# A change to a kernel

A Trainium2 kernel in Tile. Each change is traced through the code before it is run; then its result is given, and at the end why.

## The inputs

From the reference program:

~~~python
D_MODEL = 1024
BATCH = 1
SEQ = 512
DEPTH = 2
PLE_DIM = 256
N_EVEN = (DEPTH + 1) // 2
N_ODD = DEPTH // 2
A_WIDTH = D_MODEL // 2
A_GROUPS = 4
A_GROUP_DIM = A_WIDTH // A_GROUPS
A_CHUNK = 128
B_HEADS = 4
B_HEAD_DIM = (D_MODEL // 2) // B_HEADS
B_WIDTH = B_HEADS * B_HEAD_DIM
B_CONV = 4
B_CHUNK = 64
C_HEADS = 8
C_HEAD_DIM = D_MODEL // (2 * C_HEADS)
C_VALUE_DIM = 2 * C_HEAD_DIM
Q_BLOCK = 128
D_FF = 4 * D_MODEL
EVEN_IN = 2 * A_WIDTH + 4 * B_WIDTH + 2 * B_HEADS
NORM_EPS = 1e-6
RES_SCALE = 0.5
CHUNK = 64
CONV_DIM = D_MODEL // 2
CONV_WIDTH = 3
HG_HEADS = 4
HG_DK = 128
HG_DV = (D_MODEL // 2) // HG_HEADS
HG_FDIM = HG_HEADS * HG_DK
HG_WIDTH = HG_HEADS * HG_DV
SB_HEADS = 16
SB_HEAD_DIM = D_MODEL // SB_HEADS
SB_WIDTH = SB_HEADS * SB_HEAD_DIM
D_FF_2 = 4 * D_MODEL
N_EVEN_2 = (DEPTH + 1) // 2
N_ODD_2 = DEPTH // 2
AB_IN = 3 * CONV_DIM + 2 * HG_FDIM + 2 * HG_WIDTH
AB_MIX = CONV_DIM + HG_WIDTH
EPS = 1e-6
_drawn_inputs = setup_inputs
def setup_inputs(seed=0):
    out = dict(first_inputs(seed))
    for name, value in second_inputs(seed + 1).items():
        if name != "x":
            out[name + "_2"] = value
    return out
def setup_inputs(seed=0):
    import zlib
    import numpy as np
    out = dict(_drawn_inputs(seed))
    spreads = {}
    factors = {'gmlp_v_gain': 3.249,
     'attn_q_gain': 2.854,
     'attn_k_gain': 3.046,
     'ln_ple': 4.688,
     'norm_mix_2': 6.713,
     'norm_mlp_2': 46.01,
     'hg_norm_2': 200.0,
     'lb_logits_2': 8.0,
     'q_norm_2': 200.0,
     'k_norm_2': 200.0,
     'w_qkv_2': 8.0,
     'w_out_c_2': 8.0}
    for name, (base, spread) in spreads.items():
        noise = np.random.default_rng([zlib.crc32(name.encode()), seed]).standard_normal(out[name].shape)
        drawn = base * np.exp(spread * noise) if base else spread * noise
        out[name] = __import__('jax').numpy.asarray(drawn.astype(out[name].dtype))
    for name, factor in factors.items():
        out[name] = (out[name] * factor).astype(out[name].dtype)
    return out
~~~

## The kernel

This version passes the check below. Parts that the changes do not touch are left out, as marked.

~~~python
import math
from contextlib import ExitStack
import numpy as np
import concourse.bass as bass
import concourse.tile as tile
from concourse import mybir
from concourse._compat import with_exitstack
F32 = mybir.dt.float32
F32R = mybir.dt.float32r
AF = mybir.ActivationFunctionType
ALU = mybir.AluOpType
MUL, ADD, SUB, MAX, MIN = ALU.mult, ALU.add, ALU.subtract, ALU.max, ALU.min
EPS = 1e-6
LAM_INIT = 0.8 - 0.6 * math.exp(-0.3 * 1)
COLS = {}
SB_BUFS = dict(x=16, ga=12, gb=8, gc=12, gd=4, s=8, n=2, raw=3, wh=3, wl=3, e=7, pre=2, acc=1, rb=1, h=8, sm=16)
PS_BUFS = dict(mm=2, pa=2, pb=2, po=1, pc=1)
HV = (slice(0, 256), slice(256, 512))
FULL = slice(0, 512)
SETS = {AF.Exp: "natural_log_exp_and_others", AF.Ln: "natural_log_exp_and_others", AF.Silu: "silu_and_others",
        AF.Gelu_apprx_tanh: "gelu_apprx_tanh_and_others", AF.Sigmoid: "sigmoid_and_others"}
def _col_layout():
    off = 0
    for name, n in [
        ("ln_mix_e", 8), ("ln_mlp", 16), ("ln_ple", 16), ("ln_mix_o", 8), ("gdn_conv", 48),
        ("gdn_out_gain", 1), ("attn_q_gain", 1), ("attn_k_gain", 1), ("attn_sub_gain", 1),
        ("norm_mix_2", 16), ("norm_mlp_2", 16), ("ada_b_2", 96), ("conv_w_2", 12), ("hg_norm_2", 4),
        ("lb_logits_2", 12), ("gmlp_v_gain", 4), ("q_norm_2", 1), ("k_norm_2", 1),
    ]:
        COLS[name] = (off, n)
        off += n
    return off
NCOLS = _col_layout()
def _consts():
# ... lines 35 to 40 left out
    w16 = f((cc >= 112) & (cc < 128)) * np.ones((128, 1), np.float32)
    base = np.concatenate([ident, ones, w16], 1)
    same = lambda n: (p // n) == (c // n)
    u64 = f(same(64) & (p <= c))
    e64 = f(same(64))
    mneg = np.where(same(64) & (p <= c), 0.0, -1e30).astype(np.float32)
    m8 = f(same(8) & (p != c))
    o16 = f(same(16) & ~same(8))
# ... lines 49 to 52 left out
    dist = p - (c4 - 384)
    nd = np.where(dist >= 0, -dist, -1e30).astype(np.float32)
    t4 = np.arange(512)[None, :]
    scan0 = f(t4 % 128 != 0) * np.ones((128, 1), np.float32)
    scan1 = f(t4 != 127) * np.ones((128, 1), np.float32)
    lm = [f(same(2 * q) & ((p // q) % 2 == 0) & ((c // q) % 2 == 1)) for q in (16, 8, 4, 2, 1)] + [ident]
    s0 = np.concatenate([scan0] + lm, 1)
    return dict(cbase=base, cl0=l0, cdt=nd, cscan=scan1, cs0=s0)
def _pack(a):
    o = {}
# ... lines 63 to 99 left out
    ws = a["w_qkv_2"][0]
    o["wq_s"] = tm(ws[:, :2048])
    o["wv_s"] = tm(ws[:, 2048:])
    o["wo_s"] = hm(a["w_out_c_2"][0])
# ... lines 104 to 110 left out
    two = lambda v: np.tile(v.reshape(64), 2).reshape(128, 1)
    cols = np.zeros((128, NCOLS), np.float32)
    def put(name, v):
        off, n = COLS[name]
        assert v.shape == (128, n), (name, v.shape)
        cols[:, off:off + n] = v
# ... lines 117 to 126 left out
class Net:
    def __init__(self, ctx, tc, I, out, taps=None):
        self.tc, self.nc, self.I, self.out = tc, tc.nc, I, out
        self.taps = taps or {}
        self.sb = ctx.enter_context(tc.tile_pool(name="sb", bufs=1))
        self.ps = ctx.enter_context(tc.tile_pool(name="ps", bufs=1, space=bass.MemoryType.PSUM))
        self.n = 0
        self.ada_todo, self.pre, self.sqs = [], [], {}
        self.set, self.load, self.users = None, None, []
    def t(self, tag, shape=(128, 512), dt=F32, bufs=None):
        self.n += 1
        return self.sb.tile(list(shape), dt, tag=tag, name=f"{tag}_{self.n}", bufs=bufs or SB_BUFS.get(tag, 1))
    def small(self, w):
        return self.t("sm", (128, 32))[:, 0:w]
    def pt(self, tag):
        self.n += 1
        return self.ps.tile([128, 512], F32, tag=tag, name=f"{tag}_{self.n}", bufs=PS_BUFS[tag])
    def tap(self, name, ap):
        if name in self.taps:
            self.nc.sync.dma_start(self.taps[name], ap)
    def col(self, name, i=0, n=1):
        off, _ = COLS[name]
        return self.cols[:, off + i:off + i + n]
    def act(self, out, in_, func, table=None, **kw):
        nc, tc = self.nc, self.tc
        name = table or SETS.get(func)
        if name is None:
            return nc.scalar.activation(out, in_, func, **kw)
        order = lambda a, b: tc.add_manual_dep(
            a.ins, b.ins.name, mybir.DependencyInfo(mybir.DependencyClass.NoSync, mybir.DependencyReason.DATA),
            reason="table sets in order")
        if name != self.set:
            self.set, old = name, self.users
            self.load = nc.scalar.preload_act_table_set(name)
            for i in old:
                order(self.load, i)
            self.users = []
        i = nc.scalar.activation(out, in_, func, **kw)
        order(i, self.load)
        self.users.append(i)
        return i
    def split(self, src, H, L, scale=None, bias=None):
        nc = self.nc
        if bias is not None:
            nc.scalar.activation(H, src, AF.Identity, bias=bias)
            nc.vector.scalar_tensor_tensor(L, src, bias, H.bitcast(F32), ADD, SUB)
        elif scale is not None:
            nc.scalar.activation(H, src, AF.Copy, scale=scale)
            nc.vector.scalar_tensor_tensor(L, src, scale, H.bitcast(F32), MUL, SUB)
        else:
            nc.scalar.activation(H, src, AF.Copy)
            nc.vector.tensor_tensor(L, src, H.bitcast(F32), SUB)
    def fetch(self, ap, c):
        raw = self.t("raw", (128, 1024))
        self.nc.sync.dma_start(raw[:], ap[:, c * 1024:(c + 1) * 1024])
        return raw
    def weights(self, ap):
        nc = self.nc
        r = []
        for c in range(2):
            raw = self.pre.pop(0) if self.pre else self.fetch(ap, c)
            H = self.t("wh", (128, 1024), F32R)
            L = self.t("wl", (128, 1024), F32R)
            self.split(raw[:], H[:], L[:])
            r.append((H, L))
        return r
    def mm3(self, ps, wH, wL, xH, xL, first, last):
        nc = self.nc
        nc.tensor.matmul(ps, wH, xH, start=first, stop=False)
        nc.tensor.matmul(ps, wH, xL, start=False, stop=False)
        nc.tensor.matmul(ps, wL, xH, start=False, stop=last)
    def all(self, it):
        for _ in it:
            pass
    def proj_fm(self, *a):
        self.all(self.fm_steps(*a))
    def proj_tm(self, *a):
        self.all(self.tm_steps(*a))
    def residual(self, *a):
        self.all(self.res_steps(*a))
    def pair_of_blocks(self, w, X, cut=None):
        ps = [None, None]
        if cut is None:
            order = [(k, c, FULL) for c in range(2) for k in range(8)]
        elif cut == "w":
            order = [(k, c, FULL) for k in range(8) for c in range(2)]
        elif cut == "k":
            order = [(k, c, hv) for hv in HV for k in range(8) for c in range(2)]
        else:
            order = [(k, c, hv) for hv in HV for c in range(2) for k in range(8)]
        for k, c, hv in order:
            if ps[c] is None:
                ps[c] = self.pt("mm")
            s = slice(k * 128, (k + 1) * 128)
            self.mm3(ps[c][:, hv], w[c][0][:, s], w[c][1][:, s], X[k][0][:, hv], X[k][1][:, hv], k == 0, k == 7)
            if k == 7 and (cut == "c" or hv is not HV[0]):
                yield c, ps[c], hv if cut == "c" else FULL
    def fm_steps(self, X, wd, groups, consume, first=False, tail=False):
        for g in groups:
            w = self.weights(self.I[wd][0, g])
            cut = first if first and g == groups[0] else "c" if tail and g == groups[-1] else None
            for c, ps, hv in self.pair_of_blocks(w, X, cut):
                if tail:
                    consume(2 * g + c, ps, hv)
                else:
                    consume(2 * g + c, ps)
                yield
    def tm_steps(self, X, wd, g, consume):
        nc = self.nc
        w = self.weights(self.I[wd][g])
        for pair in range(2):
            ps, o = self.pt("mm"), {}
            for i in range(2):
                tb = 2 * pair + i
                q = slice(tb * 128, (tb + 1) * 128)
                o[tb] = ps[:, i * 256:(i + 1) * 256]
                for k in range(8):
                    H, L = w[k // 4]
                    s = slice((k % 4) * 256, (k % 4 + 1) * 256)
                    xH, xL = X[k][0][:, q], X[k][1][:, q]
                    nc.tensor.matmul(o[tb], xH, H[:, s], start=k == 0, stop=False)
                    nc.tensor.matmul(o[tb], xH, L[:, s], start=False, stop=False)
                    nc.tensor.matmul(o[tb], xL, H[:, s], start=False, stop=k == 7)
            for tb in o:
                consume(tb, o[tb])
            yield
    def rsqrt_small(self, x, n):
        nc = self.nc
        y = self.small(n)
        self.act(y[:], x, AF.Ln)
        self.act(y[:], y[:], AF.Exp, scale=-0.5)
        return self.newton(x, y[:], self.small(n))
    def newton(self, x, y, t):
        nc = self.nc
        nc.vector.tensor_tensor(t[:], y, y, MUL)
        nc.vector.scalar_tensor_tensor(t[:], t[:], -0.5, x, MUL, MUL)
        nc.vector.scalar_tensor_tensor(y, t[:], 1.5, y, ADD, MUL)
        return y
    def st_add(self, j, hv=FULL):
        nc = self.nc
        if hv.start == 0:
            self.sqs[j] = self.t("acc" if j == 0 else "n")
        sq = self.sqs[j]
        nc.scalar.activation(sq[:, hv], self.h[j][:, hv], AF.Square)
        if j == 0:
            self.acc = sq
        else:
            (nc.gpsimd if j < 6 else nc.vector).tensor_tensor(self.acc[:, hv], self.acc[:, hv], sq[:, hv], ADD)
    def st_half(self, i):
        nc = self.nc
        if i == 0:
            self.stat, self.spread = self.pt("pc"), self.pt("po")
            self.sx, self.sr = self.small(4), self.small(4)
        c = slice(2 * i, 2 * i + 2)
        for tb in (2 * i, 2 * i + 1):
            mk = nc.tensor.matmul(self.stat[:, tb:tb + 1], self.acc[:, tb * 128:(tb + 1) * 128], self.ones[:, 0:1], start=True, stop=True)
        if "MARKS" in globals() and i == 0:
            MARKS.append((self.stage, mk.ins.name if hasattr(mk, "ins") else mk.name))
        nc.vector.tensor_scalar(self.sx[:, c], self.stat[:, c], 1.0 / 1024, EPS, MUL, ADD)
        nc.gpsimd.tensor_tensor(self.sr[:, c], self.sx[:, c], self.half[:, 0:2], ALU.pow)
        for tb in (2 * i, 2 * i + 1):
            nc.tensor.matmul(self.spread[:, tb * 128:(tb + 1) * 128], self.sr[:, tb:tb + 1].broadcast_to([128, 128]), self.ident[:], start=True, stop=True)
    def st_end(self, square=False):
        rB = self.t("rb")
        for i in range(2):
            self.st_half(i)
            self.nc.scalar.activation(rB[:, HV[i]], self.spread[:, HV[i]], AF.Square if square else AF.Copy)
        return rB, self.sr
    def x_deferred(self, name, i0=0):
        X = [(self.t("x", dt=F32R), self.t("x", dt=F32R)) for k in range(8)]
        for k in range(8):
            self.split(self.h[k][:], X[k][0][:], X[k][1][:], scale=self.col(name, i0 + k))
        return X
    def x_modulated(self, gcol, scol):
        nc = self.nc
        X = [(self.t("x", dt=F32R), self.t("x", dt=F32R)) for k in range(8)]
        for i in range(2):
            self.st_half(i)
            for k in range(8):
                tmp = self.t("s")[:, 0:256]
                nc.vector.scalar_tensor_tensor(tmp, self.h[k][:, HV[i]], gcol[:, k:k + 1], self.spread[:, HV[i]], MUL, MUL)
                self.split(tmp, X[k][0][:, HV[i]], X[k][1][:, HV[i]], bias=scol[:, k:k + 1])
        return X
    def x_plain(self, src, tag="x"):
        H, L = self.t(tag, dt=F32R), self.t(tag, dt=F32R)
        self.split(src, H[:], L[:])
        return (H, L)
    def mlp(self, X, w1, w2, rr=None, gate=None, final=False):
        nc = self.nc
        for half in range(2):
            hid = []
            for g in range(8):
                w = self.weights(self.I[w1][0, half * 8 + g])
                for _, ps, _ in self.pair_of_blocks(w, X, "k" if gate is not None and half == 0 and g == 0 else None):
# ... lines 321 to 324 left out
                    i = len(hid)
                    hH = self.t("ga" if i < 6 else "gb" if i < 10 else "gc", dt=F32R)
                    hL = self.t("ga" if i < 6 else "gb" if i < 10 else "gc", dt=F32R)
                    self.split(q[:], hH[:], hL[:])
                    hid.append((hH, hL))
                self.ada_step(8)
            for g in range(4):
# ... lines 332 to 334 left out
                def finish(c, hv):
# ... lines 336 to 339 left out
                    else:
                        m = self.t("s")[:, hv]
                        nc.vector.tensor_tensor(m, p, rr[:, hv], MUL)
                        (nc.vector if half else nc.gpsimd).tensor_tensor(h, h, m, ADD)
                    if half == 1:
                        if final:
# ... lines 346 to 348 left out
                for kt in range(2):
                    w = self.weights(self.I[w2][half * 2 + kt, g])
                    for hv in parts:
                        for c in range(2):
                            H, L = w[c]
# ... lines 354 to 360 left out
    def mlp1(self, l):
        rr, _ = self.st_end(square=True)
        X = self.x_deferred("ln_mlp", 8 * l)
        if l == 0:
            self.ada_begin()
        self.mlp(X, f"w1_{l}", f"w2_{l}", rr=rr)
    def ple(self, l):
        nc = self.nc
        praw = self.t("raw", (128, 1024))
        nc.sync.dma_start(praw[:], self.I["pT"][l])
        pH, pL = self.t("wh", (128, 1024), F32R), self.t("wl", (128, 1024), F32R)
# ... lines 372 to 374 left out
        for j in range(8):
# ... lines 376 to 380 left out
            pp.append(self.t("gb"))
            nc.scalar.activation(pp[j][:], ps[:], AF.Copy)
        rB, _ = self.st_end()
        X = self.x_deferred("ln_ple", 8 * l)
        def consume(j, ps, hv):
            g, h = self.t("s")[:, hv], self.h[j][:, hv]
            nc.vector.tensor_tensor(g, ps[:, hv], rB[:, hv], MUL)
            self.act(g, g, AF.Sigmoid)
            (nc.vector if j >= 6 else nc.gpsimd).tensor_tensor(g, pp[j][:, hv], g, MUL)
            nc.vector.tensor_tensor(h, h, g, ADD)
            self.st_add(j, hv)
        self.proj_fm(X, f"wg_{l}", range(4), consume, False, True)
    def res_steps(self, X, wd, half, gate=None, last=None, ahead=None):
        nc = self.nc
        last = half == 1 if last is None else last
        A4 = range(4)
        for g in range(2):
            w = self.weights(self.I[wd][half, g])
            if g == 0 and ahead == "k":
                order = [(b, (0, 1, 2), FULL) for b in A4] + [(b, (3,), FULL) for b in A4]
            elif g == 0 and ahead == "h":
                order = [(b, A4, hv) for hv in HV for b in A4]
            elif g == 1 and last and gate is not None:
                order = [(0, A4, FULL), (1, A4, FULL)] + [(b, A4, hv) for hv in HV for b in (2, 3)]
            else:
                order = [(b, A4, FULL) for b in A4]
            ps = {}
            for b, ks, hv in order:
                j, (H, L) = 4 * g + b, w[b // 2]
                if b not in ps:
                    ps[b] = self.pt("pa" if g == 0 and ahead and b >= 2 else "mm")
                p, h = ps[b][:, hv], self.h[j][:, hv]
                for k in ks:
                    s = slice((b % 2 * 4 + k) * 128, (b % 2 * 4 + k + 1) * 128)
                    self.mm3(p, H[:, s], L[:, s], X[k][0][:, hv], X[k][1][:, hv], k == 0, k == 3)
                if 3 not in ks:
                    continue
                if gate is None:
                    nc.vector.tensor_tensor(h, p, h, ADD)
                else:
                    nc.vector.scalar_tensor_tensor(h, p, gate[:, j:j + 1], h, MUL, ADD)
                if last:
                    self.st_add(j, hv)
                yield
    def small_params(self):
        nc = self.nc
# ... lines 427 to 432 left out
        lam = self.lam = self.t("lam", (128, 1))
        nc.vector.tensor_scalar(lam[:], lm2[:, 0:1], lm2[:, 1:2], LAM_INIT, SUB, ADD)
        mx, e3, lb, l1 = self.small(4), self.small(12), self.t("lb", (128, 4)), self.t("lb1", (128, 4))
        self.lb, self.l1 = lb, l1
        lg = self.col("lb_logits_2", 0, 12)
        nc.vector.tensor_tensor(mx[:], lg[:, 0:4], lg[:, 4:8], MAX)
        nc.vector.tensor_tensor(mx[:], mx[:], lg[:, 8:12], MAX)
        e33 = e3[:].rearrange("p (a b) -> p a b", a=3)
        nc.vector.tensor_tensor(e33, lg.rearrange("p (a b) -> p a b", a=3), mx[:, None, :].broadcast_to([128, 3, 4]), SUB)
        self.act(e3[:], e3[:], AF.Exp)
        nc.vector.tensor_tensor(mx[:], e3[:, 0:4], e3[:, 4:8], ADD)
# ... lines 444 to 447 left out
    def even(self):
# ... lines 449 to 460 left out
        X = self.x_deferred("ln_mix_e")
        vt, us, qkv, zs = {}, {}, {}, {}
        def vc(g):
            def f(tb, ps):
                if g == 0:
                    vt[tb] = self.t("gb")
                nc.scalar.activation(vt[tb][:, g * 256:(g + 1) * 256], ps, AF.Copy, scale=r[:, tb:tb + 1])
            return f
        def uc(j, ps):
            us[j] = self.t("gb")
            nc.vector.tensor_tensor(us[j][:], ps[:], rB[:], MUL)
        def zc(j, ps):
            zs[j] = self.t("gc")
            nc.vector.tensor_tensor(zs[j][:], ps[:], rB[:], MUL)
        cs = self.pt("po")
        def conv(blk, ps):
            pre = self.t("pre", (128, 516))
            nc.gpsimd.memset(pre[:, 0:4], 0.0)
            nc.vector.tensor_tensor(pre[:, 4:516], ps[:], rB[:], MUL)
            w = lambda j: self.col("gdn_conv", blk * 4 + j)
            c = self.t("s")
            nc.scalar.activation(c[:], pre[:, 1:513], AF.Copy, scale=w(0))
            for j in range(1, 4):
                nc.vector.scalar_tensor_tensor(c[:], pre[:, 1 + j:513 + j], w(j), c[:], MUL, ADD)
            o = self.t("ga")
            self.act(o[:], c[:], AF.Silu)
            qkv[blk] = o
# ... lines 488 to 498 left out
        wr3 = wraw[:, 0:64].rearrange("p (k c) -> p k c", k=8)
        nc.scalar.activation(w3[:, :, 0:8], wr3, AF.Copy)
        nc.vector.tensor_tensor(w3[:, :, 8:16], wr3, w3[:, :, 0:8].bitcast(F32), SUB)
        pf = self.pt("pa")
        for k in range(8):
            nc.tensor.matmul(pf[0:16, :], wba[:, k * 16:k * 16 + 16], X[k][0][:], start=k == 0, stop=False)
            nc.tensor.matmul(pf[0:8, :], wba[:, k * 16:k * 16 + 8], X[k][1][:], start=False, stop=k == 7)
        sf = self.t("s")
        nc.vector.tensor_copy(sf[0:16, :], pf[0:16, :])
        pba = self.pt("pa")
        for tb in range(4):
# ... lines 510 to 518 left out
        nc.sync.dma_start(gws[:], I["gws"])
        nc.gpsimd.affine_select(gws[:], gws[:], [[0, 4], [1, 128]], ALU.is_ge, 0.0, base=0, channel_multiplier=-1)
        def fills():
            for g in range(2):
                yield from self.tm_steps(X, "we_v", g, vc(g))
            yield from self.fm_steps(X, "we_u", range(2), uc)
            yield from self.fm_steps(X, "we_z", range(2), zc)
        fill = fills()
        gb, gl = self.t("gb8", (128, 32)), self.t("gl", (128, 16))
        gb3 = v4(gb)
# ... lines 529 to 537 left out
        nc.vector.tensor_scalar(u, y, 1.0, None, ADD)
        nc.vector.scalar_tensor_tensor(d, u, -1.0, y, ADD, SUB)
        self.act(u, u, AF.Ln)
        nc.vector.tensor_tensor(u, u, d, SUB)
        nc.vector.scalar_tensor_tensor(u, a, 0.0, u, MAX, ADD)
        self.act(ea, self.rows[:, 0:4], AF.Exp)
        nc.vector.scalar_tensor_tensor(v4(gl), s16(u), -1.0, ea[:, None, :].broadcast_to([128, 4, 4]), MUL, MUL)
# ... lines 545 to 550 left out
        nc.vector.tensor_tensor(v4(bexp), v4(bexp), beta3, MUL)
        nc.vector.tensor_tensor(v4(kdc), v4(pgc[:, 16:32]), gc3, SUB)
        self.act(kdc[:], kdc[:], AF.Exp)
        self.small_params()
        prow = self.pt("pa")
        for tb in range(4):
# ... lines 557 to 559 left out
        def spread(ps, i):
            e = self.identR[0:8, i:i + 1].broadcast_to([8, 128])
            nc.tensor.matmul(ps[:], e, rowH[0:8, :], start=True, stop=False)
            nc.tensor.matmul(ps[:], e, rowL[0:8, :], start=False, stop=True)
        x, y = self.t("s"), self.t("s")
        nc.vector.tensor_scalar(x[:], cs[:], EPS, None, ADD)
# ... lines 566 to 570 left out
        self.split(y[:], yH[:], yL[:])
        next(fill)
        next(fill)
        st = [dict() for _ in range(4)]
        def prepare(hd):
            s = st[hd]
            qn, kn, v = qkv[hd], qkv[4 + hd], qkv[8 + hd]
            for n, blk in enumerate((4 + hd, hd)):
                ps = self.pt("pa" if n % 2 else "pb")
                e = self.identR[:, 16 * blk:16 * blk + 1].broadcast_to([128, 128])
                nc.tensor.matmul(ps[:], e, yH[:], start=True, stop=False)
                nc.tensor.matmul(ps[:], e, yL[:], start=False, stop=True)
                nc.vector.tensor_tensor(qkv[blk][:], qkv[blk][:], ps[:], MUL)
            pg = self.pt("pb")
# ... lines 585 to 630 left out
        for tb in range(4):
# ... lines 632 to 652 left out
        def gate():
# ... lines 654 to 668 left out
            Y = []
# ... lines 670 to 679 left out
        fill, done = gate(), []
        for tb in range(4):
# ... lines 682 to 716 left out
            if tb == 1:
                Y = [(self.t("gb", dt=F32R), self.t("gb", dt=F32R)) for _ in range(4)]
# ... lines 719 to 726 left out
    def head_out(self, o, hv, gain, gate, H, L, tag):
        nc = self.nc
        rs = self.t("n")[:, hv]
        o = o[:, hv]
        nc.scalar.activation(rs, o, AF.Square)
        ps = self.pt(tag)[:, hv]
        nc.tensor.matmul(ps, self.ones[:], rs, start=True, stop=True)
        self.act(rs, ps, AF.Ln, scale=1.0 / 128, bias=self.eps[:])
        self.act(rs, rs, AF.Exp, scale=-0.5)
        nc.vector.tensor_tensor(rs, rs, gate[:, hv], MUL)
        nc.vector.scalar_tensor_tensor(o, o, gain, rs, MUL, MUL)
        self.split(o, H[:, hv], L[:, hv])
    def solve(self, st, H, M8, OM, b4, v4, tbs):
        nc = self.nc
        ident = self.ident
        def mm(l, r, hd):
            p = self.pt("pb" if hd % 2 else "pa")
            for tb in range(4):
                nc.tensor.matmul(p[:, tbs[tb]], l[:, tbs[tb]], r[:, tbs[tb]], start=True, stop=True)
            return p
        def tr(l, hd):
            p = self.pt("pb" if hd % 2 else "pa")
            for tb in range(4):
                nc.tensor.transpose(p[:, tbs[tb]], l[:, tbs[tb]], ident[:])
            return p
        copy = lambda o, p: nc.scalar.activation(o[:], p[:], AF.Copy)
        A = {h: st[h]["N"] for h in H}
        B = {h: self.t("gd") for h in H}
        D = {h: self.t("e") for h in H}
        E = {h: self.t("e") for h in H}
# ... lines 757 to 782 left out
        for lev in range(3):
# ... lines 784 to 788 left out
            for h in H:
                p = mm(E[h], B[h], h)
                nc.vector.tensor_tensor(D[h][:], D[h][:], p[:], SUB)
            yield
            if lev < 2:
                for h in H:
                    copy(E[h], tr(D[h], h))
                yield
        for h in H:
            st[h]["D"] = D[h]
    def qk_norm(self, tiles):
        nc = self.nc
        v = lambda t: t[:].rearrange("p (a b) -> p a b", b=64)
        ss = self.small(32)
        for i, t in enumerate(tiles):
            sq = self.t("n")
            nc.scalar.activation(sq[:], t[:], AF.Square)
            nc.vector.tensor_reduce(ss[:, 8 * i:8 * i + 8], v(sq), axis=mybir.AxisListType.X, op=ADD)
        nc.vector.tensor_scalar(ss, ss, 1.0 / 64, EPS, MUL, ADD)
        y = self.rsqrt_small(ss, 32)
        for i, t in enumerate(tiles):
            nc.vector.tensor_tensor(v(t), v(t), y[:, 8 * i:8 * i + 8, None].broadcast_to([128, 8, 64]), MUL)
    def stacks(self, tiles, c, gain, both, tag):
        nc = self.nc
        ps = self.pt("pc")
        for tb in range(4):
# ... lines 815 to 817 left out
        for i in range(2):
            a, b = (slice(0, 64), slice(64, 128))[::1 if i == 0 else -1]
            g = gain[a]
            T1 = self.t(tag, dt=F32R)
            nc.scalar.activation(T1[a], ps[a], AF.Copy, scale=g)
            nc.vector.scalar_tensor_tensor(T1[b], ps[a], g, T1[a].bitcast(F32), MUL, SUB)
            T2 = None
            if both:
                T2 = self.t(tag, dt=F32R)
                nc.scalar.activation(T2[b], ps[a], AF.Copy, scale=g)
                nc.vector.scalar_tensor_tensor(T2[a], ps[a], g, T1[a].bitcast(F32), MUL, SUB)
            r.append((T1, T2))
        return r
    def to_feature(self, t):
        ps = self.pt("pb")
        for tb in range(4):
            q = slice(tb * 128, (tb + 1) * 128)
            self.nc.tensor.transpose(ps[:, q], t[:, q], self.ident[:])
        return ps
    def head_norm(self, t, s4):
        nc = self.nc
        nc.vector.tensor_scalar(s4, s4, 1.0 / 128, EPS, MUL, ADD)
        y = self.rsqrt_small(s4, 4)
        v = t[:].rearrange("p (a b) -> p a b", a=4)
        nc.vector.tensor_tensor(v, v, y[:, :, None].broadcast_to([128, 4, 128]), MUL)
    def odd(self):
        nc, I = self.nc, self.I
        ND = self.t("gc")
        nc.sync.dma_start(ND[:], I["cdt"])
        rB, r = self.st_end()
        X = self.x_deferred("ln_mix_o")
# ... lines 849 to 852 left out
        nc.vector.tensor_scalar(sg[:], self.col("attn_sub_gain"), 1.0 - LAM_INIT, None, MUL)
        raw, V, O, S4 = {}, {}, {}, {}
        def evac(g):
            def f(tb, ps):
                if tb % 2 == 0:
                    raw[g, tb // 2] = self.t("ga")
                nc.scalar.activation(raw[g, tb // 2][:, (tb % 2) * 256:(tb % 2) * 256 + 256], ps, AF.Copy, scale=r[:, tb:tb + 1])
            return f
        def vevac(g):
            def f(tb, ps):
                if g % 2 == 0:
                    V[tb, g // 2] = self.t("gb")
                nc.scalar.activation(V[tb, g // 2][:, (g % 2) * 256:(g % 2) * 256 + 256], ps, AF.Copy, scale=r[:, tb:tb + 1])
            return f
        def prep(h):
            p = h // 2
            return (self.stacks([raw[p, 0], raw[p, 1]], h % 2, qg[:, h:h + 1], False, "gd"),
                    self.stacks([raw[p + 4, 0], raw[p + 4, 1]], h % 2, self.col("attn_k_gain"), True, "gc"))
        def probs(h, Q, K, qb):
            N = (qb + 1) * 128
            M = max(N, 256)
# ... lines 874 to 876 left out
            for rr in range(2):
                ps = self.pt("pa")
                nc.tensor.matmul(ps[:, 0:M], Q[rr][0][:, tbs[qb]], K[rr][0][:, 0:M], start=True, stop=False)
                nc.tensor.matmul(ps[:, 0:M], Q[rr][0][:, tbs[qb]], K[rr][1][:, 0:M], start=False, stop=True)
                l = self.t("s")
                nc.vector.tensor_tensor_reduce(l[:, 0:N], ps[:, 0:N], ND[:, 512 - N:512], 1.0, -3e38, ADD, MAX, m[:, rr:rr + 1])
                lg.append(l)
            nc.vector.tensor_scalar(m, m, -inv, None, MUL)
# ... lines 885 to 888 left out
            nc.vector.tensor_scalar(lg[1][:, 0:N], lg[1][:, 0:N], s[:, 1:2], None, MUL)
            nc.vector.scalar_tensor_tensor(lg[0][:, 0:N], lg[0][:, 0:N], s[:, 0:1], lg[1][:, 0:N], MUL, SUB)
            return lg
        def mix(h, qb, lg):
            N = (qb + 1) * 128
            pt = self.pt("pb")
            for kb in range(qb + 1):
                nc.tensor.transpose(pt[:, tbs[kb]], lg[0][:, tbs[kb]], self.ident[:])
            nc.scalar.activation(lg[1][:, 0:N], pt[:, 0:N], AF.Copy)
            po = self.pt("po")
            for kb in range(qb + 1):
                nc.tensor.matmul(po[:, 0:128], lg[1][:, tbs[kb]], V[kb, h // 4][:, tbs[h % 4]], start=kb == 0, stop=kb == qb)
            if qb == 0:
                O[h], S4[h] = self.t("ga"), self.small(4)
            nc.scalar.activation(O[h][:, tbs[qb]], po[:, 0:128], AF.Copy)
            nc.scalar.activation(lg[0][:, 0:128], po[:, 0:128], AF.Square, accum_out=S4[h][:, qb:qb + 1])
            if qb == 3:
                self.head_norm(O[h], S4[h])
        def feature(h, tag):
            ps = self.to_feature(O[h])
            Y[h] = H, L = self.t(tag, dt=F32R), self.t(tag, dt=F32R)
            self.split(ps[:], H[:], L[:], scale=sg[:])
        def pair(p):
            for g in (p, p + 4):
                yield from self.tm_steps(X, "wq_o", g, evac(g))
            self.qk_norm([raw[g, i] for g in (p, p + 4) for i in range(2)])
            qk[2 * p] = prep(2 * p)
            if p < 3:
                yield from self.tm_steps(X, "wv_o", p, vevac(p))
        def closing():
            yield from self.tm_steps(X, "wv_o", 3, vevac(3))
            yield from self.res_steps([Y[i] for i in range(4)], "wo_o", 0)
        qk, Y = {}, {}
        self.all(pair(0))
        prev = None
        for h in range(8):
            if h % 2 == 0:
                fill = pair(h // 2 + 1) if h < 6 else closing()
            for qb in range(4):
                if h % 2 == 0 and qb == 2:
# ... lines 929 to 932 left out
                prev = (h, qb, lg)
                next(fill, None)
                if h == 5:
                    feature(qb, "gc" if qb == 3 else "e")
# ... lines 937 to 941 left out
            if h % 2:
                self.all(fill)
        self.residual([Y[i] for i in range(4, 8)], "wo_o", 1, None, None, "k")
    def ada_begin(self):
        nc = self.nc
        self.crow = []
        for i in range(2):
            t = self.t("pre", (128, 516))
            nc.sync.dma_start(t[:, 0:512], self.I["c_row"][:, i * 512:(i + 1) * 512])
            self.act(t[:, 0:512], t[:, 0:512], AF.Silu)
            self.crow.append(t)
        self.mod, self.mod2 = self.t("mod", (128, 96)), self.t("mod2", (128, 192))
        self.ada_todo = [(j, i) for j in range(96) for i in range(2)]
    def ada_step(self, n):
        nc = self.nc
        while n and self.ada_todo:
            n -= 1
            j, i = self.ada_todo.pop(0)
            w = self.t("e")
            nc.sync.dma_start(w[:], self.I["ada_w"][j // 48, j % 48, :, i * 512:(i + 1) * 512])
            nc.vector.tensor_tensor_reduce(w[:], w[:], self.crow[i][:, 0:512], 1.0, 0.0, MUL, ADD, self.mod2[:, 2 * j + i:2 * j + i + 1])
            if not self.ada_todo:
                nc.vector.tensor_tensor(self.mod[:], self.mod2[:, 0::2], self.mod2[:, 1::2], ADD)
                nc.vector.tensor_tensor(self.mod[:], self.mod[:], self.col("ada_b_2", 0, 96), ADD)
    def mods(self, l, part):
        nc = self.nc
        o = l * 48 + part * 24
        g = self.small(8)
        nm = self.col("norm_mlp_2" if part else "norm_mix_2", 8 * l, 8)
        nc.vector.scalar_tensor_tensor(g[:], self.mod[:, o + 8:o + 16], 1.0, nm, ADD, MUL)
        return g[:], self.mod[:, o:o + 8], self.mod[:, o + 16:o + 24]
    def conv_hgrn(self):
# ... lines 974 to 976 left out
        X = self.x_modulated(gcol, scol)
# ... lines 978 to 985 left out
        LM = [lmt[i // 4][:, (i % 4) * 128:(i % 4) * 128 + 128] for i in range(6)]
        fs, qs, hg, V = {}, {}, {}, {}
        def fc(j, ps):
            fs[j] = self.t("ga")
            self.act(fs[j][:], ps[:], AF.Sigmoid)
            nc.vector.tensor_scalar(fs[j][:], fs[j][:], self.l1[:, j:j + 1], self.lb[:, j:j + 1], MUL, ADD)
        def qc(j, ps):
            qs[j] = self.t("ga")
            nc.scalar.activation(qs[j][:], ps[:], AF.Copy)
        def ic(g):
            def f(tb, ps):
                if g == 0:
                    V[tb] = self.t("ga")
                nc.scalar.activation(V[tb][:, g * 256:(g + 1) * 256], ps, AF.Copy)
            return f
        def gc(j, ps):
            hg[j] = self.t("gc")
            nc.scalar.activation(hg[j][:], ps[:], AF.Copy)
        ac, ab = {}, {}
        def acv(j, ps):
            if j < 4:
                ab[j] = self.t("gb")
                nc.scalar.activation(ab[j][:], ps[:], AF.Copy)
            elif j < 8:
                ac[j - 4] = self.t("gb")
                nc.scalar.activation(ac[j - 4][:], ps[:], AF.Copy)
            else:
                i = j - 8
                pre = self.t("pre", (128, 516))
                nc.gpsimd.memset(pre[:, 0:4], 0.0)
                nc.vector.tensor_tensor(pre[:, 4:516], ps[:], ac[i][:], MUL)
                w = lambda q: self.col("conv_w_2", i * 3 + q)
                c = ac[i]
                nc.scalar.activation(c[:], pre[:, 2:514], AF.Copy, scale=w(0))
                nc.vector.scalar_tensor_tensor(c[:], pre[:, 3:515], w(1), c[:], MUL, ADD)
                nc.vector.scalar_tensor_tensor(c[:], pre[:, 4:516], w(2), c[:], MUL, ADD)
                nc.gpsimd.tensor_tensor(ab[i][:], c[:], ab[i][:], MUL)
        self.proj_fm(X, "wab_f", range(2), fc, "k")
        bs = []
        for hd in range(4):
            bs.append(self.t("gc"))
            lf = self.t("s")
            self.act(lf[:], fs[hd][:], AF.Ln, bias=self.tiny[:], table="natural_log")
            nc.gpsimd.tensor_scalar(fs[hd][:], fs[hd][:], -1.0, 1.0, MUL, ADD)
            nc.vector.tensor_tensor_scan(bs[hd][:], scan0[:], lf[:], 0.0, MUL, ADD)
        self.proj_fm(X, "wab_q", range(2), qc)
        for g in range(2):
            self.proj_tm(X, "wab_i", g, ic(g))
        def fills():
            yield from self.fm_steps(X, "wab_g", range(2), gc)
            yield from self.fm_steps(X, "wab_a", [2, 0, 4, 3], acv)
        fill = fills()
        for hd in range(4):
            q, k, b = qs[hd], fs[hd], bs[hd]
            eb, qb = self.t("e"), self.t("gd")
            self.act(eb[:], b[:], AF.Exp)
            nc.gpsimd.tensor_tensor(qb[:], q[:], eb[:], MUL)
            el = self.t("gcol", (128, 8), F32, 4)
            nc.vector.tensor_copy(el[:, 0:4], v4(eb)[:, :, 127])
            kd = eb
            nc.vector.tensor_tensor(v4(kd), v4(b)[:, :, 127:128].broadcast_to([128, 4, 128]), v4(b), SUB)
            self.act(kd[:], kd[:], AF.Exp)
            nc.gpsimd.tensor_tensor(kd[:], kd[:], k[:], MUL)
            pk = self.pt("pb")
            for c in range(4):
                nc.tensor.transpose(pk[:, tbs[c]], kd[:, tbs[c]], ident[:])
            nc.scalar.activation(kd[:], pk[:], AF.Copy)
            sc = self.t("gd")
            nc.gpsimd.memset(sc[:], 0.0)
            for li, m in enumerate((64, 32, 16, 8, 4, 2, 1, 0)):
                if m:
                    nb = 256 // m
                    vm = lambda t: t[:].rearrange("p (a b) -> p a b", b=2 * m)
                    e, z = self.t("s"), self.t("s")
                    nc.vector.tensor_tensor(vm(e), vm(b), vm(b)[:, :, m - 1:m].broadcast_to([128, nb, 2 * m]), SUB)
                    self.act(vm(e)[:, :, 0:m], vm(e)[:, :, 0:m], AF.Exp, scale=-1.0)
                    self.act(vm(e)[:, :, m:2 * m], vm(e)[:, :, m:2 * m], AF.Exp)
                    nc.gpsimd.tensor_tensor(vm(z)[:, :, 0:m], vm(e)[:, :, 0:m], vm(k)[:, :, 0:m], MUL)
                    nc.gpsimd.tensor_tensor(vm(z)[:, :, m:2 * m], vm(e)[:, :, m:2 * m], vm(q)[:, :, m:2 * m], MUL)
                    l, r = z, z
                else:
# ... lines 1067 to 1075 left out
                if li in (1, 4, 6):
                    next(fill, None)
            if hd == 0:
                self.tap("sc0", sc[:])
            po = self.pt("po")
            S, S4 = None, self.t("e")
            for c in range(4):
                v = V[c][:, tbs[hd]]
                nc.tensor.matmul(po[:, tbs[c]], sc[:, tbs[c]], v, start=True, stop=c == 0)
                if c:
                    nc.tensor.matmul(po[:, tbs[c]], qb[:, tbs[c]], S, start=False, stop=True)
                if c < 3:
                    p = self.pt("pb")
                    nc.tensor.matmul(p[:, 0:128], kd[:, tbs[c]], v, start=True, stop=True)
                    S2 = S4[:, tbs[c]]
                    if S is None:
                        nc.vector.tensor_copy(S2, p[:, 0:128])
                    else:
                        nc.vector.scalar_tensor_tensor(S2, S, el[:, c:c + 1], p[:, 0:128], MUL, ADD)
                    S = S2
            nc.scalar.activation(q[:], po[:], AF.Copy)
            sq, s4 = self.t("n"), self.small(4)
            nc.scalar.activation(sq[:], q[:], AF.Square)
            nc.vector.tensor_reduce(s4, v4(sq), axis=mybir.AxisListType.X, op=ADD)
            self.head_norm(q, s4)
        self.all(fill)
        for hd in range(4):
            self.act(hg[hd][:], hg[hd][:], AF.Silu)
        Y = []
        for hd in range(4):
            ps = self.to_feature(qs[hd])
            nc.vector.scalar_tensor_tensor(hg[hd][:], ps[:], self.col("hg_norm_2", hd), hg[hd][:], MUL, MUL)
            Y.append(self.x_plain(hg[hd][:], "ga"))
        self.proj_fm(X, "wab_a", [1, 5], acv)
        self.residual(Y, "wo_ab", 1, gate, False)
        Y = [self.x_plain(ab[i][:]) for i in range(4)]
        self.residual(Y, "wo_ab", 0, gate, True, "k")
    def stick(self):
        nc, I = self.nc, self.I
        gcol, scol, gate = self.mods(1, 0)
        X = self.x_modulated(gcol, scol)
        scan1 = self.t("gc")
        nc.sync.dma_start(scan1[:], I["cscan"])
        tbs = [slice(i * 128, (i + 1) * 128) for i in range(4)]
        qg = self.t("qg", (128, 8))[:, 0:1]
        nc.vector.tensor_scalar(qg[:], self.col("q_norm_2"), 0.125, None, MUL)
        raw, V = {}, {}
        def evac(g):
            def f(tb, ps):
                if tb % 2 == 0:
                    raw[g, tb // 2] = self.t("ga")
                nc.scalar.activation(raw[g, tb // 2][:, (tb % 2) * 256:(tb % 2) * 256 + 256], ps, AF.Copy)
            return f
        def vevac(g):
            def f(tb, ps):
                if g % 2 == 0:
                    V[tb, g // 2] = self.t("gb")
                nc.scalar.activation(V[tb, g // 2][:, (g % 2) * 256:(g % 2) * 256 + 256], ps, AF.Copy)
            return f
        SEG = [((0, 0), (2, 128)), ((3, 0),), ((1, 0),)]
        def prep(b):
            p = b // 2
            return (self.stacks([raw[p, 0], raw[p, 1]], b % 2, qg, False, "gd"),
                    self.stacks([raw[p + 4, 0], raw[p + 4, 1]], b % 2, self.col("k_norm_2"), True, "gc"))
        def weigh(Q, K, hh, seg):
            W = sum((tb + 1) * 128 for tb, _ in seg)
            z = self.pt("pa")
            for tb, o in seg:
                N = max((tb + 1) * 128, 256)
                nc.tensor.matmul(z[:, o:o + N], Q[hh][0][:, tbs[tb]], K[hh][0][:, 0:N], start=True, stop=False)
                nc.tensor.matmul(z[:, o:o + N], Q[hh][0][:, tbs[tb]], K[hh][1][:, 0:N], start=False, stop=True)
            l, e = self.t("s"), self.t("e")
            nc.scalar.activation(l[:, 0:W], z[:, 0:W], AF.Abs)
            self.act(l[:, 0:W], l[:, 0:W], AF.Exp, scale=-1.0)
            self.act(l[:, 0:W], l[:, 0:W], AF.Ln, bias=self.one[:])
            nc.vector.scalar_tensor_tensor(l[:, 0:W], z[:, 0:W], 0.0, l[:, 0:W], MIN, SUB)
            nc.vector.tensor_tensor(e[:, 0:W], l[:, 0:W], z[:, 0:W], SUB)
            dcol = [o + tb * 128 for tb, o in seg]
            def diag(t):
                if len(dcol) == 2:
                    v = t[:].rearrange("p (a b) -> p a b", a=4)[:, 0::3, :]
                    pat = [[0, 2], [-1, 128]]
                else:
                    v = t[:, dcol[0]:dcol[0] + 128]
                    pat = [[-1, 128]]
                nc.gpsimd.affine_select(v, v, pat, ALU.is_gt, 0.0, base=0, channel_multiplier=1)
            diag(e)
            d0 = scan1[:, ::-1] if len(seg) == 2 else self.one[:].broadcast_to([128, W])
            nc.vector.tensor_tensor_scan(e[:, 0:W][:, ::-1], d0, e[:, 0:W][:, ::-1], 0.0, MUL, ADD)
            nc.vector.tensor_tensor(l[:, 0:W - 1], l[:, 0:W - 1], e[:, 1:W], ADD)
            self.act(l[:, 0:W], l[:, 0:W], AF.Exp)
            diag(l)
            return l, e, W
        def mix(b, hh, seg, l, wT, W, po):
            pt = self.pt("pb")
            for c in range(W // 128):
                nc.tensor.transpose(pt[:, tbs[c]], l[:, tbs[c]], self.ident[:])
            nc.scalar.activation(wT[:, 0:W], pt[:, 0:W], AF.Copy)
            head = 2 * b + hh
            for tb, o in seg:
                for sb in range(tb + 1):
                    vv = V[sb, head // 8][:, (head % 8) * 64:(head % 8) * 64 + 64]
                    nc.tensor.matmul(po[:, tb * 128 + hh * 64:tb * 128 + hh * 64 + 64],
                                     wT[:, o + sb * 128:o + sb * 128 + 128], vv, start=sb == 0, stop=sb == tb)
        def out(gi):
            Y = [self.x_plain(self.to_feature(O[b])[:]) for b in range(4 * gi, 4 * gi + 4)]
            yield from self.res_steps(Y, "wo_s", gi, gate, None, "k" if gi else None)
        def pair(p):
            for g in (p, p + 4):
                yield from self.tm_steps(X, "wq_s", g, evac(g))
            self.qk_norm([raw[g, i] for g in (p, p + 4) for i in range(2)])
            yield
            qk[2 * p] = prep(2 * p)
            yield from self.tm_steps(X, "wv_s", p, vevac(p))
        O, qk = {}, {}
        self.all(pair(0))
        wait, po = [], None
        def drain(po):
            b, hh, seg, r = wait.pop(0)
            if hh == 0 and seg is SEG[0]:
                po = self.pt("po")
            mix(b, hh, seg, *r, po)
            if hh == 1 and seg is SEG[2]:
                O[b] = self.t("ga")
                nc.vector.tensor_copy(O[b][:], po[:])
            return po
        AHEAD = 4
        for b in range(8):
            if b % 2 == 0:
                fill = pair(b // 2 + 1) if b < 6 else out(0)
            for i in range(6):
                if b % 2 == 0 and i == 3:
                    qk[b + 1] = prep(b + 1)
                hh, seg = i // 3, SEG[i % 3]
                wait.append((b, hh, seg, weigh(*qk[b], hh, seg)))
                if len(wait) > AHEAD:
                    po = drain(po)
                if i in (1, 2, 4, 5):
                    next(fill, None)
            while b == 7 and wait:
                po = drain(po)
            if b % 2:
                self.all(fill)
        self.all(out(1))
    def mlp2(self, l, final=False):
        g, s, gate = self.mods(l, 1)
        X = self.x_modulated(g, s)
        self.mlp(X, f"v1_{l}", f"v2_{l}", gate=gate, final=final)
    def setup(self):
        nc, I = self.nc, self.I
        self.cols = self.t("cols", (128, NCOLS))
        nc.sync.dma_start(self.cols[:], I["cols"])
        self.h = [self.t("h", bufs=8) for _ in range(8)]
        for j in range(8):
            nc.sync.dma_start(self.h[j][:], I["xT"][j])
            if j in (0, 2):
                self.pre.append(self.fetch(I["we_qkv"][0, 0], j // 2))
        base = self.t("base", (128, 496))
        nc.sync.dma_start(base[:], I["cbase"])
        self.ident, self.ones = base[:, 0:128], base[:, 128:256]
        self.identR = self.t("identR", (128, 128), F32R)
        nc.vector.tensor_copy(self.identR[:], base[:, 0:128])
        self.w16 = base[:, 256:496]
        self.rows = self.t("rows", (128, 264))
        nc.sync.dma_start(self.rows[:], I["rows"])
        for name, w, v in (("half", 16, -0.5), ("eps", 1, EPS), ("one", 1, 1.0), ("tiny", 1, 1e-19)):
            t = self.t(name, (128, w))
            nc.vector.memset(t[:], v)
            setattr(self, name, t)
    def tap_h(self, name):
        if name in self.taps:
            for j in range(8):
                self.nc.sync.dma_start(self.taps[name][j], self.h[j][:])
    def run(self, stop=None):
        stages = [
            ("setup", self.setup), ("st", lambda: [self.st_add(j) for j in range(8)]),
            ("even", self.even), ("mlp0", lambda: self.mlp1(0)), ("ple0", lambda: self.ple(0)),
            ("odd", self.odd), ("mlp1", lambda: self.mlp1(1)), ("ple1", lambda: self.ple(1)),
            ("ada2", lambda: self.ada_step(192)),
            ("hgrn", self.conv_hgrn), ("mlp2", lambda: self.mlp2(0)), ("stick", self.stick),
            ("mlp3", lambda: self.mlp2(1, True)),
        ]
        for name, f in stages:
# ... lines 1259 to 1264 left out
def kernel_body(ctx: ExitStack, tc: tile.TileContext, I, out, taps=None, stop=None):
    Net(ctx, tc, I, out, taps).run(stop)
def kernel(**inputs):
    import concourse.bacc as _bacc
    from concourse.bass_utils import run_bass_kernel_spmd as _run
    a = {k: np.asarray(v) for k, v in inputs.items()}
    arrays = _pack(a)
    nc = _bacc.Bacc("TRN2", target_bir_lowering=False, num_devices=1)
    I = {n: nc.dram_tensor(f"in_{n}", v.shape, F32, kind="ExternalInput").ap() for n, v in arrays.items()}
    out = nc.dram_tensor("out_0_dram", (8, 128, 512), F32, kind="ExternalOutput").ap()
# ... lines 1275 to 1280 left out
~~~

## The check

Each version is built for the chip and then run in the instruction-level simulator with its race detector on. The run must end, and the outputs must be finite and agree with the reference within bounds. A version can fail by a data race, a semaphore race, a deadlock, NaN or inf, wrong values, a read of memory that it has not written, or a refusal by the build. The simulator fills memory that was never written with NaN and refuses most reads of bytes that still belong to an earlier tile. Tile gives a tile its slot at its first write; tiles of one tag take their slots in the order in which the code first writes them, while other ready work may be reordered; a deadlock over slots is found when the kernel is built.

## Change 1, to the kernel above

~~~diff
--- before.py
+++ after.py
@@ -231,7 +231,7 @@
                 else:
                     consume(2 * g + c, ps)
                 yield
-    def tm_steps(self, X, wd, g, consume):
+    def tm_steps(self, X, wd, g, consume, whole=False):
         nc = self.nc
         w = self.weights(self.I[wd][g])
         for pair in range(2):
@@ -247,8 +247,11 @@
                     nc.tensor.matmul(o[tb], xH, H[:, s], start=k == 0, stop=False)
                     nc.tensor.matmul(o[tb], xH, L[:, s], start=False, stop=False)
                     nc.tensor.matmul(o[tb], xL, H[:, s], start=False, stop=k == 7)
-            for tb in o:
-                consume(tb, o[tb])
+            if whole:
+                consume(pair, ps[:])
+            else:
+                for tb in o:
+                    consume(tb, o[tb])
             yield
     def rsqrt_small(self, x, n):
         nc = self.nc
@@ -1122,9 +1125,8 @@
         raw, V = {}, {}
         def evac(g):
             def f(tb, ps):
-                if tb % 2 == 0:
-                    raw[g, tb // 2] = self.t("ga")
-                nc.scalar.activation(raw[g, tb // 2][:, (tb % 2) * 256:(tb % 2) * 256 + 256], ps, AF.Copy)
+                raw[g, tb] = self.t("ga")
+                nc.scalar.activation(raw[g, tb][:], ps, AF.Copy)
             return f
         def vevac(g):
             def f(tb, ps):
@@ -1148,8 +1150,7 @@
             nc.scalar.activation(l[:, 0:W], z[:, 0:W], AF.Abs)
             self.act(l[:, 0:W], l[:, 0:W], AF.Exp, scale=-1.0)
             self.act(l[:, 0:W], l[:, 0:W], AF.Ln, bias=self.one[:])
-            nc.vector.scalar_tensor_tensor(l[:, 0:W], z[:, 0:W], 0.0, l[:, 0:W], MIN, SUB)
-            nc.vector.tensor_tensor(e[:, 0:W], l[:, 0:W], z[:, 0:W], SUB)
+            nc.vector.scalar_tensor_tensor(e[:, 0:W], z[:, 0:W], 0.0, l[:, 0:W], MAX, ADD)
             dcol = [o + tb * 128 for tb, o in seg]
             def diag(t):
                 if len(dcol) == 2:
@@ -1162,7 +1163,7 @@
             diag(e)
             d0 = scan1[:, ::-1] if len(seg) == 2 else self.one[:].broadcast_to([128, W])
             nc.vector.tensor_tensor_scan(e[:, 0:W][:, ::-1], d0, e[:, 0:W][:, ::-1], 0.0, MUL, ADD)
-            nc.vector.tensor_tensor(l[:, 0:W - 1], l[:, 0:W - 1], e[:, 1:W], ADD)
+            nc.vector.tensor_tensor(l[:, 0:W], z[:, 0:W], e[:, 0:W], SUB)
             self.act(l[:, 0:W], l[:, 0:W], AF.Exp)
             diag(l)
             return l, e, W
@@ -1182,7 +1183,7 @@
             yield from self.res_steps(Y, "wo_s", gi, gate, None, "k" if gi else None)
         def pair(p):
             for g in (p, p + 4):
-                yield from self.tm_steps(X, "wq_s", g, evac(g))
+                yield from self.tm_steps(X, "wq_s", g, evac(g), True)
             self.qk_norm([raw[g, i] for g in (p, p + 4) for i in range(2)])
             yield
             qk[2 * p] = prep(2 * p)
@@ -1210,7 +1211,7 @@
                 wait.append((b, hh, seg, weigh(*qk[b], hh, seg)))
                 if len(wait) > AHEAD:
                     po = drain(po)
-                if i in (1, 2, 4, 5):
+                if i in (0, 2, 3, 5):
                     next(fill, None)
             while b == 7 and wait:
                 po = drain(po)
~~~

### Trace

1. The diff, hunk by hunk.
   - `tm_steps` gains `whole=False`. When it is set, one `consume(pair, ps[:])` per PSUM tile of tag "mm" replaces two half-tile calls.
   - `evac` in `stick` creates `raw[g, tb]` (tag "ga") on every call and copies 512 columns.
   - In `weigh`, two vector instructions on `l` and `e` become one writing `e` from `z` (tag "pa") and `l`, with MAX and ADD.
   - After the scan, `l[:, 0:W]` is `z - e` instead of `l[:, 0:W-1] + e[:, 1:W]`.
   - `pair` passes `True` for "wq_s".
   - Fill steps move from i in (1, 2, 4, 5) to (0, 2, 3, 5).

2. Are the right columns of `raw` written under the right keys? For pair 0, tb is 0, 1 and `o[tb] = ps[:, i * 256:(i + 1) * 256]` covers 0:256 and 256:512. The old copy put tb at `(tb % 2) * 256` of `raw[g, tb // 2]`. The new copy moves the whole bank into `raw[g, 0]`, then `raw[g, 1]` for pair 1. Keys and columns match what `qk_norm` and `prep` read. The tile is 512 fp32, one 2 KiB bank.

3. Does the second group's `start=k == 0` damage the first half? The group for i=0 has finished its eight k before i=1 starts. As the Trainium skill's PSUM page states, a first matmul clears bits over the bank and not data, so columns 0:256 keep their sums. Other callers ("we_v", "wq_o", "wv_o", "wv_s", "wab_i") take the default False and keep `for tb in o`. This hunk closes.

4. Is the algebra of `weigh` kept? Before the change, l = min(z,0) - ln(1+exp(-|z|)) = logsigmoid(z), and e = l - z = -softplus(z). Now e = max(z,0) + ln(1+exp(-|z|)) = +softplus(z). The old exponent at column c was logsigmoid(z[c]) plus the suffix of -softplus over columns after c. The new one is z[c] minus the inclusive suffix. Since logsigmoid(z) = z - softplus(z), the two agree wherever e[c] has not been masked.

5. Does the two-part segment still separate? SEG[0] is tb 0 at offset 0 and tb 2 at 128, so W = 128 + 384 = 512 and `dcol` is [0, 384]. `scan1` is 0 at column 127, so the reversed scan drops the state from column 128 there. Column 127 then holds only its own masked softplus. SEG[1] is W = 512 with tb 3, dcol 384; SEG[2] is W = 256 with dcol 128. Both use a scan factor of one. The boundary closes.

6. Are the new operands legal and written? `e` is written over 0:W before `diag(e)`. The new instruction reads one PSUM tensor, `z`, and one SBUF tensor, `l`; the later subtraction reads `z` and `e`. Each has a single PSUM input, as the VectorE rule requires. All W columns of `z` were written: 0:256 then 128:512 for SEG[0], 0:512 for SEG[1], 0:256 for SEG[2]. Columns 128:256 are overwritten by tb 2 with `start=True`, as intended.

7. Can the longer life of `z` deadlock tag "pa" (2 slots)? Its last reader is now after `diag(e)` and the scan. None of those needs another "pa" tile: the chain is scalar, vector, gpsimd, vector. The next `weigh` waits for an older `z`, whose readers come earlier in the code. `out(0)` has `ahead` None, so it uses only "mm"; `out(1)` uses "pa" after all weighing. No cycle.

8. Does the moved fill exhaust slots? For even b, two steps run before `prep(b + 1)` at i == 3, as before (0, 2 against 1, 2). At b=4, i=2, "ga" holds raw of pair 2 (4), half of pair 3 (2) and O[0..2] (3), which is 9 of 12. At i=3 `prep(5)` frees four, O[3] is drained, then a new raw comes, giving 7.
   On odd b the fifth step (`qk_norm`) comes at i=0 and the sixth (`prep`) at i=2, as before. By then the even b's Q is finished, so "gd" holds 2 + 2 of 4. Tag "gc" holds `scan1` plus 8 of 12.
   At b=6, i=0, `out(0)` reads O[0..3]. O[3] is drained at item 6·3+9 = 27, which is b=4, i=3, well before. X was last used in `pair(3)`, exhausted at the end of b=5. The schedule closes.

9. What does the exponent hold in the masked columns, which are also computed? `diag(e)` keeps p - c > 0 and writes 0.0 on and above the diagonal of the diagonal block. For column c at or after the row, every e from c to the end of that part is 0, so its suffix is 0. The new `l` there is z - 0 = z. Then `self.act(l[:, 0:W], l[:, 0:W], AF.Exp)` runs before `diag(l)`, so exp(z) is taken unbounded. Previously `l` was logsigmoid(z) plus nonpositive terms; at a part's closing column 127 it could also add the next part's suffix, itself nonpositive. It never exceeded 0 and exp never exceeded 1.

10. How large can z be? fp32 exp overflows just above 88.7. `qk_norm` gives each 64-wide head rms 1, so |q| and |k| are 8, and `qg` carries 0.125. For uniform gains |z| is at most 8·gq·gk. The inputs multiply `q_norm_2` and `k_norm_2` by 200 each. If the drawn gains are near one, gq·gk is about 40000 and typical z is in the tens of thousands, so about half of the diagonal blocks' masked entries overflow. If they are drawn near 0.02, both become about 4 and z has a spread near 16, with tails near 80. The base draw is not printed, so this is not settled. A normalisation gain near one is the more natural draw.

11. Does a later line remove the inf? `diag(l)` selects 0.0 into exactly those columns, and `mix` reads `l` only afterwards. The output would therefore stay finite if the select discards the old value. The activation itself still writes inf to `l`, and the check's faults include NaN or inf on the way. In unmasked columns, z - e cancels large values, but a weight that matters has a small remaining suffix, so the absolute error is about one ulp of z. Wrong values are less likely.

12. Weighing. The whole-tile copy, slots, PSUM life and algebra on kept entries all close. The one open danger is `Exp` on masked columns, where the removed form bounded the argument by 0 and the new one leaves raw z. With gains scaled by 200 on both sides, overflow to inf before the second `diag` is the likelier course. Whether it counts depends on the unprinted base draw and on inf being caught at that write. The forecast is inf on the way, with a substantial chance of passing because the mask hides it.

Verdict before the run: it produces NaN or inf (chance of passing: 42 in 100).

### Result

The version produced NaN or inf.

~~~text
NonfiniteError: dt.float32@s_3260_17502_set:[[512, 128], [1, 512]]_acted has 9433 nonfinite elements, 14.39361572265625%
~~~

## Trying a fix

Step 9 found it: in tag-"s" tile `l`, 9433 of 128 x 512 elements (14.39%) are nonfinite. Only `SEG[0]`, with two diagonal blocks, masks that many (16512). The mask must precede `Exp`, using a negative fill; this removes the overflow without another instruction.

~~~diff
--- before.py
+++ after.py
@@ -1153,5 +1153,5 @@
             nc.vector.scalar_tensor_tensor(e[:, 0:W], z[:, 0:W], 0.0, l[:, 0:W], MAX, ADD)
             dcol = [o + tb * 128 for tb, o in seg]
-            def diag(t):
+            def diag(t, fill):
                 if len(dcol) == 2:
                     v = t[:].rearrange("p (a b) -> p a b", a=4)[:, 0::3, :]
@@ -1160,11 +1160,11 @@
                     v = t[:, dcol[0]:dcol[0] + 128]
                     pat = [[-1, 128]]
-                nc.gpsimd.affine_select(v, v, pat, ALU.is_gt, 0.0, base=0, channel_multiplier=1)
-            diag(e)
+                nc.gpsimd.affine_select(v, v, pat, ALU.is_gt, fill, base=0, channel_multiplier=1)
+            diag(e, 0.0)
             d0 = scan1[:, ::-1] if len(seg) == 2 else self.one[:].broadcast_to([128, W])
             nc.vector.tensor_tensor_scan(e[:, 0:W][:, ::-1], d0, e[:, 0:W][:, ::-1], 0.0, MUL, ADD)
             nc.vector.tensor_tensor(l[:, 0:W], z[:, 0:W], e[:, 0:W], SUB)
+            diag(l, -1e30)
             self.act(l[:, 0:W], l[:, 0:W], AF.Exp)
-            diag(l)
             return l, e, W
         def mix(b, hh, seg, l, wT, W, po):
~~~

Masked columns now hold a finite -1e30, whose `Exp` is 0, the value `mix` needs. On kept columns the inclusive suffix is at least softplus(z), so `z - e` stays at or below 0 apart from rounding. Tile counts and the last reader of `z` are unchanged. The remaining risk is a hidden value error: subtracting large sums can cost about one ulp of z in the exponent. That should stay small where a weight matters. Chance of passing: 87 in 100.

The patched version passed the check.

The run confirms that masking before `Exp` removes the nonfinite values and that the outputs agree with the reference; how much precision `z - e` costs was not shown, and the patched version was not run on a chip. It cures the fault: masked arguments are bounded, not hidden. It keeps the whole change and gives up only that `Exp` could start before the second select. No other printed place needs mending.

## Why change 1 failed

The deciding rule comes from the message: an infinite result of an activation fails even if a later select overwrites it. Before the change log-sigmoid plus nonpositive terms kept `Exp` at or below 1, although `diag(l)` also came last.

On a chip the old `diag(l)` would write 0.0 over those entries before `mix` reads them, so likely only the checker objects; that was not run.

The trace in hindsight. The forecast was right. Step 9 decided it, with step 10 for the size of z.

Step 7 has a false only: "`out(0)` has `ahead` None, so it uses only "mm"". `out` also calls `to_feature`, which takes `self.pt("pb")`; the finding about "pa" stands. In step 8, the "as before" about odd b holds for the sixth step alone: with the old (1, 2, 4, 5) the fifth came at i=1, not i=0; the slot counts do not depend on that.

Step 10 rested on a guess about the unprinted base draw; the overflow shows that z often exceeds about 88.7. Step 11's doubt is settled too: the check objects before the later select can hide the inf. Its expectation that wrong values were less likely agrees with the patched version, which keeps `z - e` and passed.

To carry over. When an exponent is rewritten so that masked entries lose the term that kept them at or below zero, check the range of `Exp` on those entries and, where it can overflow, mask or bound its argument first, because the check rejects an inf that a later select would overwrite.
